# A change to a kernel

A Trainium2 kernel in raw Bass. Each change is traced through the code before it is run; then its result is given, and at the end why.

## The inputs

From the reference program:

~~~python
D_MODEL = 1024
BATCH = 1
SEQ = 512
DEPTH = 1
CHUNK = 64
EPS = 1e-6
D_RNN = 1024
RNN_BLOCKS = 8
RNN_BW = D_RNN // RNN_BLOCKS
CONV_W = 4
RG_C = 8.0
GLA_HEADS = 4
GLA_DK = 128
GLA_DV = 256
GLA_RANK = 16
GLA_TAU = 16.0
N_EXPERTS = 128
TOP_K = 8
D_EXPERT = 256
D_SHARED = 256
ROUTED_SCALE = 2.5
MOE_BLOCK = 64
IN_SPLITS = (D_RNN, D_RNN, GLA_HEADS * GLA_DK, GLA_HEADS * GLA_DK, GLA_HEADS * GLA_DV, GLA_HEADS * GLA_DV, GLA_RANK, D_MODEL, D_MODEL)
N_IN = 2 * D_RNN + 2 * GLA_HEADS * GLA_DK + 2 * GLA_HEADS * GLA_DV + GLA_RANK + 2 * D_MODEL
kernel_name = 'hybrid_rglru_gla_moe_adaln_encoder'
_drawn_inputs = setup_inputs
def setup_inputs(seed: int = 0) -> dict:
    key = jax.random.key(seed)
    ks = jax.random.split(key, 32)
    L, D = DEPTH, D_MODEL
    def nrm(k, shape, scale):
        return jax.random.normal(k, shape, jnp.float32) * scale
    def gain(k, shape):
        return 1.0 + 0.02 * jax.random.normal(k, shape, jnp.float32)
    a_pow = jax.random.uniform(ks[12], (L, D_RNN), jnp.float32, minval=0.9, maxval=0.999)
    a0 = a_pow ** (1.0 / RG_C)
    rg_lambda = jnp.log(a0) - jnp.log1p(-a0)
    return {
        'x': nrm(ks[0], (BATCH, SEQ, D), 1.0),
        'c': nrm(ks[1], (BATCH, D), 1.0),
        'ada_w': nrm(ks[2], (L, D, 6 * D), 0.5 * D ** -0.5),
        'ada_b': nrm(ks[3], (L, 6 * D), 0.02),
        'norm1_g': gain(ks[4], (L, D)),
        'w_in': nrm(ks[5], (L, D, N_IN), D ** -0.5),
        'conv_w': nrm(ks[6], (L, CONV_W, D_RNN), CONV_W ** -0.5),
        'conv_b': nrm(ks[7], (L, D_RNN), 0.02),
        'rg_wa': nrm(ks[8], (L, RNN_BLOCKS, RNN_BW, RNN_BW), RNN_BW ** -0.5),
        'rg_ba': nrm(ks[9], (L, D_RNN), 0.02),
        'rg_wx': nrm(ks[10], (L, RNN_BLOCKS, RNN_BW, RNN_BW), RNN_BW ** -0.5),
        'rg_bx': nrm(ks[11], (L, D_RNN), 0.02),
        'rg_lambda': rg_lambda,
        'gla_w_up': nrm(ks[13], (L, GLA_RANK, GLA_HEADS * GLA_DK), GLA_RANK ** -0.5),
        'gla_b_up': nrm(ks[14], (L, GLA_HEADS * GLA_DK), 0.02),
        'gla_norm_g': gain(ks[15], (L, GLA_HEADS, GLA_DV)),
        'w_branch_a': nrm(ks[16], (L, D_RNN, D), D_RNN ** -0.5),
        'w_branch_b': nrm(ks[17], (L, GLA_HEADS * GLA_DV, D), (GLA_HEADS * GLA_DV) ** -0.5),
        'w_out': nrm(ks[18], (L, D, D), D ** -0.5),
        'norm2_g': gain(ks[19], (L, D)),
        'router_w': nrm(ks[20], (L, D, N_EXPERTS), D ** -0.5),
        'router_b': nrm(ks[21], (L, N_EXPERTS), 0.01),
        'exp_w_gu': nrm(ks[22], (L, N_EXPERTS, D, 2 * D_EXPERT), D ** -0.5),
        'exp_w_down': nrm(ks[23], (L, N_EXPERTS, D_EXPERT, D), D_EXPERT ** -0.5),
        'shared_w_gu': nrm(ks[24], (L, D, 2 * D_SHARED), D ** -0.5),
        'shared_w_down': nrm(ks[25], (L, D_SHARED, D), D_SHARED ** -0.5),
        'final_g': gain(ks[26], (D,)),
    }
def setup_inputs(seed=0):
    import zlib
    import numpy as np
    out = dict(_drawn_inputs(seed))
    spreads = {}
    factors = {'norm1_g': 3.348,
     'rg_ba': 49.061,
     'rg_bx': 37.958,
     'gla_b_up': 7.915,
     'gla_norm_g': 22.325,
     'final_g': 7.63,
     'conv_b': 4.903,
     'norm2_g': 6.638,
     'router_b': 4.176}
    for name, (base, spread) in spreads.items():
        noise = np.random.default_rng([zlib.crc32(name.encode()), seed]).standard_normal(out[name].shape)
        drawn = base * np.exp(spread * noise) if base else spread * noise
        out[name] = __import__('jax').numpy.asarray(drawn.astype(out[name].dtype))
    for name, factor in factors.items():
        out[name] = (out[name] * factor).astype(out[name].dtype)
    return out
~~~

## The kernel

This version passes the check below. Parts that the changes do not touch are left out, as marked.

~~~python
from contextlib import ExitStack
import concourse.bass as bass
from concourse import mybir
ALU = mybir.AluOpType
ACT = mybir.ActivationFunctionType
F32 = mybir.dt.float32
F32R = mybir.dt.float32r
BF16 = mybir.dt.bfloat16
U32 = mybir.dt.uint32
AX_X = mybir.AxisListType.X
P = 128
T = 512
TT = T // P
D = 1024
KT = D // P
NC = 512
CHUNK = 64
NCHUNK = T // CHUNK
HEADS = 4
DK = 128
DV = 256
RANK = 16
RNN_BLOCKS = 8
CONV_W = 4
RG_C = 8.0
EPS = 1e-6
E = 128
TOP_K = 8
DE = 256
STREAMS = 2
W = P // STREAMS
PARTS = (T * TOP_K - E) // W + E
MOE_BLOCKS = -(-PARTS // STREAMS)
UNROLL, SPAN = 4, 4
SPANS = -(-MOE_BLOCKS // (UNROLL * SPAN))
AHEAD = 4
STEPS = SPANS * SPAN * UNROLL + 2 * UNROLL
STAGES = 6 - STREAMS
PAIRS = STREAMS // 2
BANK_STEPS = 5, 7, 1, 2
TILE_SLOTS = P * TOP_K + TOP_K
NO_ROW = 2 * T
TABLE = STREAMS * STEPS
WORDS = PAIRS * STEPS
SUM_GROUPS = 4
ROUTED_SCALE = 2.5
BANKS = 8
W_RX, W_RG, W_Q, W_K, W_V, W_OG, W_LR, W_GA, W_GB = 0, 1024, 2048, 2560, 3072, 4096, 5120, 5136, 6160
ADA_AFTER = {("yb", 0): (4, 5), ("ga", 0): (6,), ("ya", 0): (7,), ("ga", 1): (8, 9), ("out", 0): (10, 11)}
PIECES = 4
PK = KT // PIECES
SPLITS = 5
def plan():
    jobs = [("vectors", "dve"), (("shift", 1), "act")]
# ... lines 55 to 78 left out
    for gate, y in (("gb", "yb"), ("ga", "ya")):
        for n in range(2):
            jobs += [((gate, j), "act") for j in range(4 * n, 4 * n + 4)]
            jobs += [(("ada", i), "dve") for i in ADA_AFTER.get((gate, n), ())]
            jobs += [((y, j), "dve") for j in range(4 * n, 4 * n + 4)]
            jobs += [(("ada", i), "dve") for i in ADA_AFTER.get((y, n), ())]
    turned = lambda t: [(("u2T", t, g), "act") for g in range(2)]
    jobs += [(("out", 0, t), "dve") for t in range(TT)]
    jobs += [(("ada", i), "dve") for i in ADA_AFTER["out", 0]]
    jobs += [(("out", 1, 0), "dve"), (("out", 1, 1), "dve")] + turned(0)
    jobs += [(("out", 1, 2), "dve")] + turned(1)
    jobs += [(("out", 1, 3), "dve")] + turned(2) + turned(3)
    jobs += [("router", "act"), ("count", "dve"), ("rank", "dve"), ("loads", "dve"), ("pos", "dve"), ("bstart_col", "dve"), ("bstart_row", "dve"), ("table", "dve")]
    jobs += [(("sgu", m), ("act", "dve")[m % 2]) for m in range(4)]
    return jobs
def layer_program(nc, x, c, ada_w, ada_b, norm1_g, w_in, conv_w, conv_b, rg_wa, rg_ba, rg_wx, rg_bx,
                  rg_lambda, gla_w_up, gla_b_up, gla_norm_g, w_branch_a, w_branch_b, w_out, norm2_g,
                  router_w, router_b, exp_w_gu, exp_w_down, shared_w_gu, shared_w_down, final_g, out):
    jobs = plan()
    J = {name: n for n, (name, _) in enumerate(jobs)}
    emptied_by = [engine for _, engine in jobs]
    emptied_n = [emptied_by[:n + 1].count(emptied_by[n]) for n in range(len(jobs))]
    with ExitStack() as ctx:
        def sb(name, shape, dt=F32, where=ctx):
            return where.enter_context(nc.sbuf_tensor(name, shape, dt))
        def sem(name):
            return ctx.enter_context(nc.semaphore(name))
        psum = ctx.enter_context(nc.psum_tensor("psum", [P, BANKS, NC], F32))
        u2_dram = nc.dram_tensor("u2_rows", (T, D), F32, kind="Internal").ap()
        h_dram = nc.dram_tensor("h_rows", (T, D), F32, kind="Internal").ap()
        slot_dram = nc.dram_tensor("expert_rows", (TT * TILE_SLOTS + 2, D), F32, kind="Internal").ap()
# ... lines 110 to 183 left out
        u2T = ring[:, 1]
        sgu_w = ring[:, 0]
# ... lines 186 to 191 left out
        router = sb("router", [P, KT, E], F32, moe)
# ... lines 193 to 235 left out
        job_done = sem("job_done")
        act_emptied = sem("act_emptied")
        dve_emptied = sem("dve_emptied")
# ... lines 239 to 330 left out
        def bank(name):
            return psum[:, J[name] % BANKS, :]
        def wait_job(eng, name):
            eng.wait_ge(job_done, J[name] + 1)
        def wait_emptied(eng, name):
            n = J[name]
            eng.wait_ge(act_emptied if emptied_by[n] == "act" else dve_emptied, emptied_n[n])
        class Own:
            def __init__(self, eng, s):
                self.eng, self.s, self.n = eng, s, 0
            def __call__(self, ins):
                self.n += 1
                ins.then_inc(self.s, 1)
            def settle(self):
                self.eng.wait_ge(self.s, self.n)
# ... lines 346 to 358 left out
        C = {name: n for n, (name, _) in enumerate(chunks)}
        split_names = [name for name, _ in chunks if name[0] != "ada"]
        S = {name: n for n, name in enumerate(split_names)}
        def last_job(name):
            kind, n = name
            return (kind, n, TT - 1) if kind in ("v", "out") else (kind, 4 * n + 3)
        def raw(p):
            return ring[:, 0, PK * p:PK * p + PK]
        ACT_FULL = (0, 1, 2, 3, 4, 5)
        def full_of(k):
            return la[:, k] if k < 4 else (t1, t2)[k - 4] if k < 6 else tmp_tok[:, 0, (k - 6) * T:(k - 5) * T]
        def place_of(name, p):
            return (PIECES * S[name] + p) % SPLITS
        def split_hi(act, name, pieces=range(PIECES)):
            for p in pieces:
                act.wait_ge(piece_in[p], 16 * (C[name] + 1))
                before = PIECES * S[name] + p - SPLITS
                if before >= 0:
                    m, q = divmod(before, PIECES)
                    if q < PIECES - 1:
                        act.wait_ge(split_used, (PIECES - 1) * m + q + 1)
                    else:
                        wait_job(act, last_job(split_names[m]))
                act.activation(w_hi[:, place_of(name, p)], raw(p), ACT.Copy).then_inc(hi_ready, 1)
        def split_lo(dve, name, pieces=range(PIECES)):
            for p in pieces:
                at = place_of(name, p)
                dve.wait_ge(hi_ready, PIECES * S[name] + p + 1)
                dve.tensor_tensor(w_lo[:, at], raw(p), w_hi[:, at].bitcast(F32), ALU.subtract).then_inc(pieces_done, 1)
        expert_gu = exp_w_gu[0].rearrange("e (p k) f -> e p k f", k=KT)
        expert_dn = exp_w_down[0].rearrange("e (p j) n -> e p j n", j=2)
        slot_rows = [slot_dram[t * TILE_SLOTS:t * TILE_SLOTS + P * TOP_K].rearrange("(p r) d -> p r d", r=TOP_K) for t in range(TT)]
        def rows_of(s):
            return row_buffers[s % UNROLL]
        def slots_of(t):
            return slots[:, t % 3]
        STAGE0 = 2
        def staged(load, first, n):
            at = (load + STAGE0) % STAGES
            return stage[:, bass.ds(at, 1), first:first + n].rearrange("p o a n -> p (o a) n")
        def turns_of(eng, n):
            turns = []
            for j in range(PAIRS):
                word = eng.value_load(turn_words[0:1, bass.ds(PAIRS * n + j, 1)], min_val=0, max_val=256 * E + E)
                turns += [word % 256, word // 256]
            return turns
        x_rows = x[0].rearrange("(t p) d -> p t d", p=P)
        SMALL = 1 + 2 * TT
        VECS = 9
        IDX = J["table"] % BANKS
        X0, GU, HT, Y0 = [(IDX + n) % BANKS for n in BANK_STEPS]
        moe_bank = lambda n: psum[:, n, :]
        def live_blocks(eng, ask=True):
            live_n = eng.value_load(live_count[0:1, 0:1], min_val=1, max_val=MOE_BLOCKS)
            with eng.Fori(0, SPANS) as span:
                with eng.If(live_n > span * (SPAN * UNROLL)):
                    with eng.Fori(0, SPAN) as group:
                        i = span * SPAN + group
                        for s in range(UNROLL):
                            b = i * UNROLL + s
                            if not ask:
                                yield i, s, b
                                continue
                            with eng.If(live_n > b):
                                yield i, s, b
                    eng.nop()
        block = ctx.enter_context(nc.Block())
        @block.sync
        def _(sp):
# ... lines 428 to 449 left out
            sp.wait_ge(pieces_done, PIECES * len(chunks))
            sp.dma_start(sgu_w, k_major(shared_w_gu[0])).then_inc(shared_in[0], 16)
            wait_emptied(sp, ("out", 1, TT - 1))
            def gu_half(e, g):
                return expert_gu[bass.ds(e, 1), :, 4 * g:4 * g + 4].rearrange("o p k f -> p (o k f)")
            def dn_whole(e):
                return expert_dn[bass.ds(e, 1)].rearrange("o p j n -> p (o j n)")
# ... lines 457 to 476 left out
            for l in range(STAGES):
                if l == STAGES - STAGE0:
                    wait_job(sp, ("sgu", TT - 1))
                    sp.wait_ge(h_out, 16 * TT)
                    sp.wait_ge(u2_ready, TT + 1)
# ... lines 482 to 492 left out
            for s in range(UNROLL):
                sp.wait_ge(gathered[s], (live_n + AHEAD - 1 - s) // UNROLL * 16 + 16)
            sp.dma_start(row_a[:], final_g.rearrange("(o d) -> o d", o=1).broadcast_to([P, D])).then_inc(fg_in, 16)
            copies = sp.value_load(load_free[0:1, bass.ds(n_loads - 1, 1)], min_val=1, max_val=TABLE)
# ... lines 497 to 513 left out
        def _(pool):
            count = Own(pool, pool_own)
            def own(ins):
                count(ins)
                count.settle()
# ... lines 519 to 552 left out
            for s in range(2):
                pool.wait_ge(scattered[s], 16)
            wait_job(pool, "router")
            pool.memset(rows_of(1), 0.0).then_inc(xg_zero, 1)
            pool.wait_ge(u2_ready, TT + 1)
# ... lines 558 to 568 left out
            def step(n):
                if not isinstance(n, int) or n > 0:
                    pool.wait_ge(step_done, n)
                pool.tensor_tensor(step_word[:], ones[0:1, 0:1], ones[0:1, 0:1], ALU.mult).then_inc(step_done, 1)
            def gather(n, s, at):
                pool.wait_ge(idx_ready, n + 1)
                step(at)
                pool.indirect_dma_start(rows_of(s), None, u2_dram, bass.IndirectOffsetOnAxis(row_idx[:, s], 0),
                                        bounds_check=T - 1, oob_is_err=False).then_inc(gathered[s], 16)
            for n in range(AHEAD):
                gather(n, n, n)
            pool.wait_ge(tables_ready, 1)
            def move_down(n, qs=range(STREAMS)):
                if not isinstance(n, int) or n:
                    pool.wait_ge(y_psum, n + 3)
                turns = turns_of(pool, n)
                for q in qs:
                    with pool.If(turns[q] > 0):
                        pool.wait_ge(dn_in, turns[q] * 16)
                        pool.tensor_copy(w_now[:, q, 4:6], staged(turns[q] + STAGES - 1, 4, 2)).then_inc(dn_moved, 1)
            move_down(0)
            for i, s, b in live_blocks(pool):
                pool.wait_ge(xT_psum, b + 1)
                gather(b + AHEAD, s, 2 * b + AHEAD)
                move_down(b + 1)
                pool.wait_ge(y_ready, b + 3)
                pool.wait_ge(add_ready, b + 1)
                step(2 * b + AHEAD + 1)
                pool.indirect_dma_start(slot_dram, bass.IndirectOffsetOnAxis(add_idx[:, s % 2], 0), y_rows[:, s % 2], None,
                                        bounds_check=TT * TILE_SLOTS - 1, oob_is_err=False).then_inc(scattered[s % 2], 16)
        @block.scalar
        def _(act):
            own = Own(act, act_own)
            act.dma_start(vec_rows[CW:CW + 32, :], conv_w[0].rearrange("j (k p) -> (j k) p", p=P)).then_inc(rows_in, 16)
            for at, v in ((CB, conv_b), (BA, rg_ba), (BX, rg_bx), (LAM, rg_lambda)):
                act.dma_start(vec_rows[at:at + 8, :], v.rearrange("o (k p) -> (o k) p", p=P)).then_inc(rows_in, 16)
            act.dma_start(vec_rows[GN:GN + 8, :], gla_norm_g[0].rearrange("h (k p) -> (h k) p", p=P)).then_inc(rows_in, 16)
            wait_emptied(act, "vectors")
# ... lines 607 to 623 left out
            def u_parts(k):
                wait_emptied(act, ("xT", k))
                act.activation(uT_hi[:, k], xnT[:, k], ACT.Identity, bias=mod_cols[:, k:k + 1], scale=mod_cols[:, KT + k:KT + k + 1]).then_inc(u_hi, 1)
                if k in ACT_FULL:
                    act.activation(full_of(k), xnT[:, k], ACT.Identity, bias=mod_cols[:, k:k + 1], scale=mod_cols[:, KT + k:KT + k + 1]).then_inc(u_full, 1)
# ... lines 629 to 641 left out
            def v_part(n):
                for t in range(TT):
                    if t == TT - 1:
                        split_hi(act, (("v", 1), ("k", 0))[n])
                    wait_job(act, ("v", n, t))
                    act.activation(v_tok[:, t, n * NC:(n + 1) * NC], bank(("v", n, t)), ACT.Copy).then_inc(act_emptied, 1)
# ... lines 648 to 721 left out
            def head_hi(j):
                act.wait_ge(o_raw, j + 1)
                act.activation(o_hi[:, j], (t1, t2)[j % 2], ACT.Copy).then_inc(o_hi_ready, 1)
# ... lines 725 to 767 left out
            for j in range(KT):
# ... lines 769 to 772 left out
                if j == 6:
                    split_hi(act, ("out", 0), range(1, PIECES))
            act.dma_start(router[:], k_major(router_w[0])).then_inc(router_in, 16)
            split_hi(act, ("out", 1))
            wait_emptied(act, ("ada", 11))
            act.dma_start(bias_row[:], router_b.broadcast_to([P, E])).then_inc(router_in, 16)
            def row_root(t):
                act.wait_ge(h_res, TT + t + 1)
                act.activation(square, x_tok[:, t], ACT.Square, accum_out=stat[:, 4 + t:5 + t]).then_inc(sums2, 1)
                act.wait_ge(sums2, t + 1)
                act.activation(rstd[:, 4 + t:5 + t], stat[:, 4 + t:5 + t], ACT.Sqrt, bias=eps[:], scale=1.0 / D).then_inc(roots2, 1)
            def keep_turned(t):
                if t < TT - 1:
                    act.wait_ge(u2_ready, t + 1)
                    act.dma_start(u2_dram.rearrange("(t p) d -> p t d", p=P)[:, t], tmp_tok[:, t % 2]).then_inc(u2_out[t % 2], 16)
                for g in range(2):
                    wait_job(act, ("u2T", t, g))
                    act.activation(u2T[:, 4 * g:4 * g + 4, t * P:(t + 1) * P], bank(("u2T", t, g)).rearrange("p (k n) -> p k n", k=4), ACT.Copy).then_inc(act_emptied, 1)
                if t == TT - 1:
                    act.wait_ge(u2_ready, TT + 1)
                    act.dma_start(u2_dram.rearrange("(t p) d -> p t d", p=P)[:, t], tmp_tok[:, t % 2]).then_inc(u2_out[t % 2], 16)
# ... lines 794 to 801 left out
            keep_turned(3)
            wait_job(act, "router")
            act.activation(scores[:].rearrange("p t e -> p (t e)"), bank("router"), ACT.Sigmoid).then_inc(act_emptied, 1)
            def shared_gate(j):
                wait_job(act, ("sgu", 2 * j))
                act.activation(sgate[:, j], bank(("sgu", 2 * j)), ACT.Silu).then_inc(act_emptied, 1)
            act.wait_ge(u2_out[0], 32)
            shared_gate(0)
            def rows_turned(n, s):
                act.wait_ge(xT_psum, n + 1)
                act.activation(xT[:, s % 2].rearrange("p k n -> p (k n)"), psum[:, X0:X0 + 2, :].rearrange("p g n -> p (g n)"), ACT.Copy).then_inc(xT_ready, 1)
            def move_second(n, qs=range(STREAMS)):
                if not isinstance(n, int) or n:
                    act.wait_ge(gu_used, 2 * n)
                turns = turns_of(act, n)
                for q in qs:
                    with act.If(turns[q] > 0):
                        act.wait_ge(gu_in[1], turns[q] * 16)
                        act.activation(w_now[:, q, 2:4], staged(turns[q] + STAGES - 1, 2, 2), ACT.Copy).then_inc(gu_moved[1], 1)
            def silu(n):
                act.wait_ge(gu_used, 2 * n + 2)
                if not isinstance(n, int) or n:
                    act.wait_ge(h_ready, n)
                act.activation(gate_h, moe_bank(GU)[:, 0:DE], ACT.Silu).then_inc(silu_done, 1)
            act.nop().then_inc(y_ready, 2)
            rows_turned(0, 0)
            act.wait_ge(tables_ready, 1)
            shared_gate(1)
            rows_turned(1, 1)
            move_second(0)
            silu(0)
            move_second(1)
            for i, s, b in live_blocks(act):
                rows_turned(b + 2, s)
                act.wait_ge(hT_psum, b + 1)
                act.activation(hT.rearrange("p j n -> p (j n)"), moe_bank(HT)[:, 0:2 * P], ACT.Copy).then_inc(hT_ready, 1)
                silu(b + 1)
                move_second(b + 2)
                act.wait_ge(w_ready, b + 1)
                act.wait_ge(scattered[s % 2], (2 * i + s // 2) * 16 + 16)
# ... lines 842 to 849 left out
        def _(dve):
# ... lines 851 to 867 left out
            def ada_row(i, row):
                wait_job(dve, ("ada", i))
                tt(row, bank(("ada", i)), row, ALU.add).then_inc(dve_emptied, 1)
            dve.wait_ge(c_ready, 1)
            def sum_rows(src, landed, acc, ks=range(KT)):
                for k in ks:
                    if k % 4 == 0:
# ... lines 875 to 884 left out
            def scale_cols(h):
                wait_job(dve, ("scale", h))
                at = mod_cols[:, KT + 4 * h:KT + 4 * h + 4]
                tt(at, bank(("scale", h))[:, 0:4], vec[:, AB + KT + 4 * h:AB + KT + 4 * h + 4], ALU.add).then_inc(dve_emptied, 1)
                wait_emptied(dve, ("scale", h))
                stt(at, at, 1.0, vec[:, N1 + 4 * h:N1 + 4 * h + 4], ALU.add, ALU.mult).then_inc(cols_ready, 1)
                dve.wait_ge(cols_ready, h + 1)
            def u_lo(k):
                if k in ACT_FULL:
                    dve.wait_ge(u_full, k + 1)
                dve.wait_ge(u_hi, k + 1)
                tt(uT_lo[:, k], full_of(k), uT_hi[:, k].bitcast(F32), ALU.subtract).then_inc(u_split, 1)
# ... lines 897 to 992 left out
            def gate_half(n):
                dve.wait_ge(scan_done, 4 * n + 4)
                for j in range(4 * n, 4 * n + 4):
                    wait_emptied(dve, ("rg", j))
                    tt(hgT[:, j], hgT[:, j], gate_rg[:, j], ALU.mult).then_inc(gated, 1)
# ... lines 998 to 1015 left out
            def head_lo(j):
                dve.wait_ge(o_hi_ready, j + 1)
                tt(o_lo[:, j], (t1, t2)[j % 2], o_hi[:, j].bitcast(F32), ALU.subtract).then_inc(o_split, 1)
# ... lines 1019 to 1057 left out
            def merged_lo(j):
                dve.wait_ge(m_hi, j + 1)
                tt(uT_lo[:, j], mT[:, j], uT_hi[:, j].bitcast(F32), ALU.subtract).then_inc(m_split, 1)
            def merge(j):
                wait_emptied(dve, ("ga", j))
                wait_job(dve, ("ya", j))
                if j:
                    dve.wait_ge(m_ready, j)
                tt(t1, bank(("ya", j)), tmpT[:, j % 4], ALU.mult).then_inc(dve_emptied, 1)
                wait_emptied(dve, ("ya", j))
                tt(mT[:, j], mT[:, j], t1, ALU.add).then_inc(m_ready, 1)
# ... lines 1069 to 1094 left out
            def out_rows(n, t):
                wait_job(dve, ("out", n, t))
                if n or t:
                    dve.wait_ge(h_res, TT * n + t)
                tt(out_part, bank(("out", n, t)), g1_row[:, n], ALU.mult).then_inc(dve_emptied, 1)
                wait_emptied(dve, ("out", n, t))
                tt(x_tok[:, t, n * NC:(n + 1) * NC], x_tok[:, t, n * NC:(n + 1) * NC], out_part, ALU.add).then_inc(h_res, 1)
            def normed_rows(t):
                dve.wait_ge(roots2, t + 1)
                own(dve.reciprocal(rstd[:, 4 + t:5 + t], rstd[:, 4 + t:5 + t]))
                own.settle()
                if t >= 2:
                    wait_job(dve, ("u2T", t - 2, 1))
                    dve.wait_ge(u2_out[t % 2], 16 * (t // 2))
                for part in ((slice(0, D),) if t < TT - 1 else (slice(0, NC), slice(NC, D))):
                    own(stt(tmp_tok[:, t % 2, part], x_tok[:, t, part], rstd[:, 4 + t:5 + t], row_a[:, part], ALU.mult, ALU.mult))
                    own.settle()
                    tt(tmp_tok[:, t % 2, part], tmp_tok[:, t % 2, part], mods[:, 2:4].rearrange("p a n -> p (a n)")[:, part], ALU.add).then_inc(u2_ready, 1)
# ... lines 1113 to 1131 left out
            dve.wait_ge(router_in, 32)
            wait_emptied(dve, "router")
            own(tt(sel[:], scores[:], bias_row[:].unsqueeze(1).broadcast_to([P, TT, E]), ALU.add))
            own.settle()
# ... lines 1136 to 1142 left out
            def shared_up(j):
                wait_job(dve, ("sgu", 2 * j + 1))
                wait_emptied(dve, ("sgu", 2 * j))
                tt(shT[:, j], sgate[:, j], bank(("sgu", 2 * j + 1)), ALU.mult).then_inc(dve_emptied, 1)
            dve.wait_ge(mask_ready, 1)
            own(tt(w_left, scores[:], mask_b[:], ALU.mult))
            dve.wait_ge(xg_zero, 1)
            own(ts(id_cols[:, 0:1], place_col[:], 1.0, None, ALU.subtract))
            own(ts(id_cols[:, 1:2], place_col[:], -1.0, 1.0, ALU.mult, ALU.add))
            wait_job(dve, "count")
            own(dve.tensor_copy(n_col[:, 0:1], bank("count")[:, 0:1]))
            stt(value_row, bank("count")[:, P:2 * P], float(P), iota_row[:], ALU.mult, ALU.subtract).then_inc(dve_emptied, 1)
            own.settle()
            wait_emptied(dve, "count")
            own(stt(value_col, n_col[:, 0:1], float(P), place_col[:], ALU.mult, ALU.subtract))
            own(ts(n_col[:, 16:16 + T // W], block_start[:, 0:T // W], n_col[:, 0:1], None, ALU.is_lt))
# ... lines 1159 to 1176 left out
            ts(upto_b, iota_row[:], key_col, 0.0, ALU.subtract, ALU.is_gt).then_inc(key_ready, 1)
            wait_job(dve, "rank")
            own(ts(spare_row, bank("rank")[:, 0:P], -2.0, spare_col, ALU.mult, ALU.add))
            own.settle()
            stt(key_row, bank("rank")[:, 0:P], 2.0, spare_row, ALU.mult, ALU.min).then_inc(dve_emptied, 1)
            wait_emptied(dve, "rank")
            ts(before_b, key_row, key_col, None, ALU.is_gt).then_inc(order_ready, 1)
            wait_job(dve, "loads")
            own(dve.memset(load_expert[:, E:E + STAGES].bitcast(F32), 0.0))
            own(dve.tensor_copy(load_expert[:, 0:E], bank("loads")[0:1, 0:E]))
            dve.tensor_copy(load_free, bank("loads")[0:1, E:2 * E]).then_inc(dve_emptied, 1)
            own.settle()
            wait_emptied(dve, "loads")
            dve.nop().then_inc(loads_ready, 1)
            own(dve.tensor_reduce(w_sum[:], w_left, AX_X, ALU.add))
# ... lines 1192 to 1194 left out
            ts(w_sum[:], w_sum[:], ROUTED_SCALE, None, ALU.mult).then_inc(w_part, 1)
            wait_job(dve, "pos")
            dve.tensor_copy(slot[:].rearrange("p t e -> p (t e)"), bank("pos")).then_inc(dve_emptied, 1)
            wait_job(dve, "bstart_col")
            own(ts(first_part, bank("bstart_col")[:, 0:1], float(W), None, ALU.mult))
            own(tt(end_part, bank("bstart_col")[:, 0:1], n_parts, ALU.add))
            ts(all_parts, bank("bstart_col")[:, 1:2], float(W), None, ALU.mult).then_inc(dve_emptied, 1)
            own.settle()
            wait_emptied(dve, "bstart_col")
            own(ts(end_part, end_part, float(W), None, ALU.mult))
            ts(over[:, 0], block_start[:], first_part, None, ALU.is_ge).then_inc(over_ready, 1)
            own.settle()
            ts(over[:, 1], block_start[:], end_part, None, ALU.is_ge).then_inc(over_ready, 1)
            wait_job(dve, "bstart_row")
            ts(sel[:, 0], bank("bstart_row")[:, 0:E], float(W), 1.0, ALU.mult, ALU.add).then_inc(dve_emptied, 1)
            wait_emptied(dve, "bstart_row")
            own(ts(live_row, block_start[0:1, :], n_col[0:1, 9:10], None, ALU.is_lt))
            own(dve.tensor_tensor_scan(w3[:, 3].rearrange("p t e -> p (t e)"), mask_b[:].rearrange("p t e -> p (t e)"),
# ... lines 1213 to 1216 left out
            own(dve.tensor_copy(live_count[:], n_col[0:1, 10:11]))
            wait_job(dve, "table")
            dve.tensor_copy(expert_row, bank("table")[0:1, 0:TABLE]).then_inc(dve_emptied, 1)
            own.settle()
            wait_emptied(dve, "table")
            own(stt(expert_words, by_pair(expert_row, 1), float(E), by_pair(expert_row, 0), ALU.mult, ALU.add))
            own(tt(slot[:], slot[:], sel[:, 0:1].broadcast_to([P, TT, E]), ALU.add))
# ... lines 1224 to 1229 left out
            def pick_rows(n):
                chosen = []
                for j in range(PAIRS):
                    word = dve.value_load(expert_words[0:1, bass.ds(PAIRS * n + j, 1)], min_val=0, max_val=E * E - 1)
                    chosen += [word % E, word // E]
                if not isinstance(n, int) or n:
                    dve.wait_ge(idx_psum, n)
                for q in range(STREAMS):
                    ts(rel[:, :, q:q + 1], slot[:, :, bass.ds(chosen[q], 1)], block_start[:, bass.ds(STREAMS * n + q, 1)], None, ALU.subtract).then_inc(rel_ready, 1)
                for q in range(STREAMS):
                    dve.tensor_copy(pick_cols[:, :, q, 2:6], w3[:, :, :, bass.ds(chosen[q], 1)].rearrange("p w t o -> p t (w o)")).then_inc(pick_ready, 1)
                dve.wait_ge(rel_ready, STREAMS * n + STREAMS)
                tt(pick.rearrange("p t (q w) -> p t q w", q=STREAMS), iota_row[:, 0:W].unsqueeze(1).unsqueeze(1).broadcast_to([P, TT, STREAMS, W]),
                   rel[:].unsqueeze(3).broadcast_to([P, TT, STREAMS, W]), ALU.is_equal).then_inc(pick_ready, 1)
            def find_rows(n, s):
                dve.wait_ge(idx_psum, n + 1)
                dve.tensor_copy(got[:, s, 0:6], moe_bank(IDX)[:, 0:6]).then_inc(found, 1)
                dve.wait_ge(found, n + 1)
                stt(row_idx[:, s], got[:, s, 0:1], float(NO_ROW), got[:, s, 1:2], ALU.add, ALU.add).then_inc(idx_ready, 1)
            def move_first(n, qs=range(STREAMS)):
                if not isinstance(n, int) or n:
                    dve.wait_ge(gu_used, 2 * n - 1)
                turns = turns_of(dve, n)
                for q in qs:
                    with dve.If(turns[q] > 0):
                        dve.wait_ge(gu_in[0], turns[q] * 16)
                        dve.tensor_copy(w_now[:, q, 0:2], staged(turns[q] + STAGES - 1, 0, 2)).then_inc(gu_moved[0], 1)
            def gated_up(n):
                dve.wait_ge(silu_done, n + 1)
                if not isinstance(n, int) or n:
                    dve.wait_ge(hT_psum, n)
                tt(h_tok, gate_h, moe_bank(GU)[:, DE:2 * DE], ALU.mult).then_inc(h_ready, 1)
# ... lines 1262 to 1281 left out
            pick_rows(0)
            find_rows(0, 0)
            pick_rows(1)
            tables()
            find_rows(1, 1)
            pick_rows(2)
            shared_up(0)
            find_rows(2, 2)
            pick_rows(3)
            find_rows(3, 3)
            pick_rows(AHEAD)
            move_first(0)
            shared_up(1)
            gated_up(0)
            move_first(1)
            for i, s, b in live_blocks(dve):
                dve.wait_ge(idx_ready, b + 1)
                dve.wait_ge(y_ready, b + 1)
                stt(row_w[:, s % 2:s % 2 + 1], got[:, s, 2:3], got[:, s, 3:4], got[:, s, 4:5], ALU.add, ALU.add).then_inc(w_ready, 1)
                dve.wait_ge(scattered[s % 2], (2 * i + s // 2) * 16 + 16)
                stt(add_idx[:, s % 2], row_idx[:, s], float(TOP_K), got[:, s, 5:6], ALU.mult, ALU.add).then_inc(add_ready, 1)
                dve.wait_ge(w_ready, b + 1)
                dve.wait_ge(add_ready, b + 1)
                find_rows(b + AHEAD, s)
                pick_rows(b + AHEAD + 1)
                gated_up(b + 1)
                move_first(b + 2)
            def normed(t):
                dve.wait_ge(roots3, t + 1)
                own(dve.reciprocal(rstd[:, t:t + 1], rstd[:, t:t + 1]))
                own.settle()
                stt(h_back[:, t], h_back[:, t], rstd[:, t:t + 1], row_a[:], ALU.mult, ALU.mult).then_inc(out_ready, 1)
# ... lines 1314 to 1335 left out
        def _(pe):
            def start_job(name):
                n = J[name]
                if n >= BANKS:
                    wait_emptied(pe, jobs[n - BANKS][0])
            def end_job(ins):
                ins.then_inc(job_done, 1)
            def product(name, lhs, rhs, dst=None, tiles=KT):
                start_job(name)
                dst = bank(name) if dst is None else dst
                for k in range(tiles):
                    mm = pe.matmul(dst, lhs(k), rhs(k), start=(k == 0), stop=(k == tiles - 1))
                end_job(mm)
            def turn(name, src, tiles):
                start_job(name)
                for i, k in enumerate(tiles):
                    mm = pe.transpose(bank(name)[:, i * P:(i + 1) * P], src(k), ident[:])
                end_job(mm)
# ... lines 1354 to 1371 left out
            def feature_major(name, acts_hi=uT_hi, acts_lo=uT_lo):
                split_jobs(name, [(name[0], j) for j in range(4 * name[1], 4 * name[1] + 4)], acts_hi, acts_lo, False)
            def token_major(name, names, first=0, acts_ready=None):
                split_jobs(name, names, uT_hi, uT_lo, True, first, acts_ready)
            def ada_product(i, acc):
                start_job(("ada", i))
                pe.wait_ge(pieces_done, PIECES * C[("ada", i)] + PIECES)
                end_job(pe.matmul(bank(("ada", i)), ones[:], acc, start=True, stop=True))
# ... lines 1380 to 1385 left out
            def shift_columns(g):
                name = ("shift", 1 + g)
                start_job(name)
                if g == 0:
                    pe.matmul(bank(name)[:, 0:4], ident[:], vec[:, AB + 4:AB + KT], start=True, stop=False)
                else:
                    pe.matmul(bank(name)[:, 0:4], ident[:], zeros[:, 0:4], start=True, stop=False)
                pe.wait_ge(shift_in[1][g], 16)
                for k in range(4 * g, 4 * g + 4):
                    for j in range(4):
                        mm = pe.matmul(bank(name)[:, j:j + 1], shift_w[:, 1, k, j * P:(j + 1) * P], c_col[:, k:k + 1], start=False, stop=(k % 4 == 3 and j == 3))
                end_job(mm)
# ... lines 1398 to 1407 left out
            def columns(name, n, acc):
                pe.wait_ge(row_sum, n)
                start_job(name)
                for j in range(4):
                    mm = pe.matmul(bank(name)[:, j:j + 1], acc[:, j * P:(j + 1) * P], ones[:, 0:1], start=True, stop=True)
                end_job(mm)
# ... lines 1414 to 1486 left out
                    for i in ADA_AFTER.get((y, n), ()):
                        ada_product(i, la[:, i % 2])
            token_major(("out", 0), [("out", 0, t) for t in range(TT)], acts_ready=m_split)
            for i in ADA_AFTER["out", 0]:
                ada_product(i, la[:, i % 2])
            def turn_u2(t):
                for g in range(2):
                    pe.wait_ge(u2_ready, t + 1 + (g if t == TT - 1 else 0))
                    turn(("u2T", t, g), lambda k: tmp_tok[:, t % 2, k * P:(k + 1) * P], range(4 * g, 4 * g + 4))
            def shared_product(t, ks):
                at = (t // 2 + 2 * (t % 2)) * P
                if ks[0] == 0:
                    start_job(("sgu", t))
                for k in ks:
                    mm = pe.matmul(bank(("sgu", t)), sgu_w[:, k, at:at + P], u2T[:, k], start=(k == 0), stop=(k == KT - 1))
                if ks[-1] == KT - 1:
                    end_job(mm)
            def route(t):
                wait_emptied(pe, ("u2T", t, 1))
                for k in range(KT):
                    mm = pe.matmul(bank("router")[:, t * E:(t + 1) * E], u2T[:, k, t * P:(t + 1) * P], router[:, k], start=(k == 0), stop=(k == KT - 1))
                return mm
            token_major(("out", 1), [("out", 1, 0), ("out", 1, 1)])
            turn_u2(0)
            token_major(("out", 1), [("out", 1, 2)], first=2)
            turn_u2(1)
            token_major(("out", 1), [("out", 1, 3)], first=3)
            turn_u2(2)
            pe.wait_ge(router_in, 32)
            start_job("router")
            for t in range(TT - 1):
                route(t)
            turn_u2(3)
            end_job(route(3))
            pe.wait_ge(shared_in[0], 16)
            shared_product(0, range(5))
            pe.wait_ge(mask_ready, 1)
            start_job("count")
            for t in range(TT):
                pe.matmul(bank("count")[:, 0:1], mask_b[:, t], ones_b[:, 0:1], start=(t == 0), stop=(t == TT - 1))
            for t in range(TT):
                mm = pe.matmul(bank("count")[:, P:2 * P], ones_b[:], mask_b[:, t], start=(t == 0), stop=(t == TT - 1))
            end_job(mm)
            pe.wait_ge(less_ready, 1)
            product("rank", lambda k: ones_b[:], lambda k: less_b, dst=bank("rank")[:, 0:P], tiles=1)
            shared_product(0, range(5, 6))
            pe.wait_ge(key_ready, 2)
            start_job("loads")
            pe.matmul(bank("loads")[0:1, 0:E], id_cols[:, 0:1], load_b, start=True, stop=True)
            end_job(pe.matmul(bank("loads")[0:1, E:2 * E], id_cols[:, 2:3], upto_b, start=True, stop=True))
            start_job("pos")
            for t in range(TT):
                for i in range(t + 1):
                    mm = pe.matmul(bank("pos")[:, t * E:(t + 1) * E], tri[:] if i == t else ones_b[:], mask_b[:, i], start=(i == 0), stop=(i == t))
            end_job(mm)
            pe.wait_ge(nb_ready, 1)
            pe.wait_ge(order_ready, 1)
            start_job("bstart_col")
            pe.matmul(bank("bstart_col")[:, 0:1], before_b, nb_rep[:, 0:1], start=True, stop=True)
            end_job(pe.matmul(bank("bstart_col")[:, 1:2], nb_rep[:], ones_b[:, 0:1], start=True, stop=True))
            product("bstart_row", lambda k: nb_rep[:], lambda k: before_b, dst=bank("bstart_row")[:, 0:E], tiles=1)
            shared_product(0, range(6, KT - 1))
            pe.wait_ge(over_ready, 2)
            product("table", lambda k: id_cols[:, k:k + 1], lambda k: over[:, k], dst=bank("table")[0:1, 0:TABLE], tiles=2)
            shared_product(0, range(KT - 1, KT))
            shared_product(1, range(6))
            def find(n):
                pe.wait_ge(pick_ready, (STREAMS + 1) * (n + 1))
                if not isinstance(n, int) or n:
                    pe.wait_ge(idx_ready, n)
                for t in range(TT):
                    for q in range(STREAMS):
                        at = slice(q * W, q * W + W)
                        mm = pe.matmul(moe_bank(IDX)[at, 0:6], pick[:, t, at], pick_cols[:, t, q], start=(t == 0), stop=(t == TT - 1))
                mm.then_inc(idx_psum, 1)
            def turn_rows(n, s, uses):
                pe.wait_ge(gathered[s], uses)
                if not isinstance(n, int) or n:
                    pe.wait_ge(xT_ready, n)
                for k in range(KT):
                    mm = pe.transpose(moe_bank(X0 + k // 4)[:, (k % 4) * P:(k % 4 + 1) * P], rows_of(s)[:, bass.ds(k, P, KT)], ident[:])
                mm.then_inc(xT_psum, 1)
            def gate_up(n, s, copies):
                pe.wait_ge(xT_ready, n + 1)
                for g in range(2):
                    pe.wait_ge(gu_moved[g], copies)
                    for k in range(4 * g, 4 * g + 4):
                        for q in range(STREAMS):
                            at = slice(q * W, q * W + W)
                            mm = pe.matmul(moe_bank(GU)[at, :], xT[:, s % 2, k, at], gu_part(q, k), start=(k == 0), stop=(k == KT - 1))
                    mm.then_inc(gu_used, 1)
            pe.nop().then_inc(y_psum, 3)
            find(0)
            shared_product(1, range(6, KT))
            shared_product(2, range(3))
            find(1)
            shared_product(2, range(3, 7))
            find(2)
            shared_product(2, range(7, KT))
            wait_emptied(pe, "router")
            wait_emptied(pe, "bstart_row")
            turn_rows(0, 0, 16)
            shared_product(3, range(KT))
            turn_rows(1, 1, 16)
            find(3)
            pe.wait_ge(tables_ready, 1)
            gate_up(0, 0, pe.value_load(copies_thru[0:1, 0:1], min_val=1, max_val=TABLE))
            wait_emptied(pe, ("sgu", 1))
            wait_emptied(pe, ("sgu", 2))
            for i, s, b in live_blocks(pe):
                copies = pe.value_load(copies_thru[0:1, bass.ds(b, 1)], min_val=1, max_val=TABLE)
                after = pe.value_load(copies_thru[0:1, bass.ds(b + 1, 1)], min_val=1, max_val=TABLE)
                turn_rows(b + 2, (s + 2) % UNROLL, 16 * (i + (s + 2) // UNROLL) + 16)
                pe.wait_ge(h_ready, b + 1)
                for j in range(2):
                    mm = pe.transpose(moe_bank(HT)[:, j * P:(j + 1) * P], h_tok[:, bass.ds(j, P, 2)], ident[:])
                mm.then_inc(hT_psum, 1)
                find(b + AHEAD)
                gate_up(b + 1, s + 1, after)
                pe.wait_ge(hT_ready, b + 1)
                pe.wait_ge(dn_moved, copies)
                pe.wait_ge(y_ready, b + 2)
                for g in range(2):
                    for j in range(2):
                        for q in range(STREAMS):
                            at = slice(q * W, q * W + W)
                            mm = pe.matmul(moe_bank(Y0 + g)[at, :], hT[:, j, at], dn_part(q, j, g), start=(j == 0), stop=(j == 1))
                mm.then_inc(y_psum, 1)
            live_n = pe.value_load(live_count[0:1, 0:1], min_val=1, max_val=MOE_BLOCKS)
            pe.wait_ge(y_ready, live_n + 2)
            pe.wait_ge(xT_ready, live_n + 2)
            pe.wait_ge(idx_ready, live_n + AHEAD)
            pe.wait_ge(h_ready, live_n + 1)
            pe.wait_ge(dve_emptied, emptied_by.count("dve"))
            pe.wait_ge(shared_in[1], 16)
            def shared_down(t):
                for n in range(2):
                    for j in range(2):
                        pe.matmul(psum[:, 2 * t + n, :], shT[:, j, t * P:(t + 1) * P], sdown_w[:, j, n * NC:(n + 1) * NC], start=(j == 0), stop=False)
# ... lines 1626 to 1636 left out
_INS = ["x", "c", "ada_w", "ada_b", "norm1_g", "w_in", "conv_w", "conv_b", "rg_wa", "rg_ba", "rg_wx", "rg_bx",
        "rg_lambda", "gla_w_up", "gla_b_up", "gla_norm_g", "w_branch_a", "w_branch_b", "w_out", "norm2_g",
        "router_w", "router_b", "exp_w_gu", "exp_w_down", "shared_w_gu", "shared_w_down", "final_g"]
def kernel(**inputs):
# ... lines 1641 to 1646 left out
    for name in _INS:
        a = _np.ascontiguousarray(inputs[name])
        arrays[f"in_{name}"] = a
        args.append(nc.dram_tensor(f"in_{name}", a.shape, _mybir.dt.from_np(a.dtype), kind="ExternalInput").ap())
    result = nc.dram_tensor("result", (1, T, D), _mybir.dt.float32, kind="ExternalOutput").ap()
# ... lines 1652 to 1655 left out
~~~

## The check

Each version is built for the chip and then run in the instruction-level simulator with its race detector on. The run must end, and the outputs must be finite and agree with the reference within bounds. A version can fail by a data race, a semaphore race, a deadlock, NaN or inf, wrong values, a read of memory that it has not written, or a refusal by the build. The simulator fills memory that was never written with NaN and refuses most reads of bytes that still belong to an earlier tile.

## Change 1, to the kernel above

~~~diff
--- before.py
+++ after.py
@@ -575,7 +575,7 @@
                 step(at)
                 pool.indirect_dma_start(rows_of(s), None, u2_dram, bass.IndirectOffsetOnAxis(row_idx[:, s], 0),
                                         bounds_check=T - 1, oob_is_err=False).then_inc(gathered[s], 16)
-            for n in range(AHEAD):
+            for n in range(AHEAD - 1):
                 gather(n, n, n)
             pool.wait_ge(tables_ready, 1)
             def move_down(n, qs=range(STREAMS)):
@@ -587,6 +587,7 @@
                         pool.wait_ge(dn_in, turns[q] * 16)
                         pool.tensor_copy(w_now[:, q, 4:6], staged(turns[q] + STAGES - 1, 4, 2)).then_inc(dn_moved, 1)
             move_down(0)
+            gather(AHEAD - 1, AHEAD - 1, AHEAD - 1)
             for i, s, b in live_blocks(pool):
                 pool.wait_ge(xT_psum, b + 1)
                 gather(b + AHEAD, s, 2 * b + AHEAD)
@@ -827,8 +828,8 @@
             rows_turned(0, 0)
             act.wait_ge(tables_ready, 1)
             shared_gate(1)
+            move_second(0)
             rows_turned(1, 1)
-            move_second(0)
             silu(0)
             move_second(1)
             for i, s, b in live_blocks(act):
@@ -1288,9 +1289,9 @@
             shared_up(0)
             find_rows(2, 2)
             pick_rows(3)
+            move_first(0)
             find_rows(3, 3)
             pick_rows(AHEAD)
-            move_first(0)
             shared_up(1)
             gated_up(0)
             move_first(1)
@@ -1493,14 +1494,16 @@
                 for g in range(2):
                     pe.wait_ge(u2_ready, t + 1 + (g if t == TT - 1 else 0))
                     turn(("u2T", t, g), lambda k: tmp_tok[:, t % 2, k * P:(k + 1) * P], range(4 * g, 4 * g + 4))
-            def shared_product(t, ks):
-                at = (t // 2 + 2 * (t % 2)) * P
-                if ks[0] == 0:
-                    start_job(("sgu", t))
-                for k in ks:
-                    mm = pe.matmul(bank(("sgu", t)), sgu_w[:, k, at:at + P], u2T[:, k], start=(k == 0), stop=(k == KT - 1))
-                if ks[-1] == KT - 1:
-                    end_job(mm)
+            shared_left = [(m, k) for m in range(TT) for k in range(KT)]
+            def shared_products(n):
+                for _ in range(n):
+                    m, k = shared_left.pop(0)
+                    at = (m // 2 + 2 * (m % 2)) * P
+                    if k == 0:
+                        start_job(("sgu", m))
+                    mm = pe.matmul(bank(("sgu", m)), sgu_w[:, k, at:at + P], u2T[:, k], start=(k == 0), stop=(k == KT - 1))
+                    if k == KT - 1:
+                        end_job(mm)
             def route(t):
                 wait_emptied(pe, ("u2T", t, 1))
                 for k in range(KT):
@@ -1519,7 +1522,7 @@
             turn_u2(3)
             end_job(route(3))
             pe.wait_ge(shared_in[0], 16)
-            shared_product(0, range(5))
+            shared_products(5)
             pe.wait_ge(mask_ready, 1)
             start_job("count")
             for t in range(TT):
@@ -1527,9 +1530,10 @@
             for t in range(TT):
                 mm = pe.matmul(bank("count")[:, P:2 * P], ones_b[:], mask_b[:, t], start=(t == 0), stop=(t == TT - 1))
             end_job(mm)
+            shared_products(1)
             pe.wait_ge(less_ready, 1)
             product("rank", lambda k: ones_b[:], lambda k: less_b, dst=bank("rank")[:, 0:P], tiles=1)
-            shared_product(0, range(5, 6))
+            shared_products(1)
             pe.wait_ge(key_ready, 2)
             start_job("loads")
             pe.matmul(bank("loads")[0:1, 0:E], id_cols[:, 0:1], load_b, start=True, stop=True)
@@ -1545,11 +1549,10 @@
             pe.matmul(bank("bstart_col")[:, 0:1], before_b, nb_rep[:, 0:1], start=True, stop=True)
             end_job(pe.matmul(bank("bstart_col")[:, 1:2], nb_rep[:], ones_b[:, 0:1], start=True, stop=True))
             product("bstart_row", lambda k: nb_rep[:], lambda k: before_b, dst=bank("bstart_row")[:, 0:E], tiles=1)
-            shared_product(0, range(6, KT - 1))
+            shared_products(3)
             pe.wait_ge(over_ready, 2)
             product("table", lambda k: id_cols[:, k:k + 1], lambda k: over[:, k], dst=bank("table")[0:1, 0:TABLE], tiles=2)
-            shared_product(0, range(KT - 1, KT))
-            shared_product(1, range(6))
+            shared_products(7)
             def find(n):
                 pe.wait_ge(pick_ready, (STREAMS + 1) * (n + 1))
                 if not isinstance(n, int) or n:
@@ -1577,18 +1580,18 @@
                     mm.then_inc(gu_used, 1)
             pe.nop().then_inc(y_psum, 3)
             find(0)
-            shared_product(1, range(6, KT))
-            shared_product(2, range(3))
+            shared_products(4)
             find(1)
-            shared_product(2, range(3, 7))
+            shared_products(4)
             find(2)
-            shared_product(2, range(7, KT))
+            shared_products(1)
             wait_emptied(pe, "router")
             wait_emptied(pe, "bstart_row")
             turn_rows(0, 0, 16)
-            shared_product(3, range(KT))
+            shared_products(2)
+            find(3)
+            shared_products(4)
             turn_rows(1, 1, 16)
-            find(3)
             pe.wait_ge(tables_ready, 1)
             gate_up(0, 0, pe.value_load(copies_thru[0:1, 0:1], min_val=1, max_val=TABLE))
             wait_emptied(pe, ("sgu", 1))
~~~

### Trace

1. Hunks in diff order.
 - Pool: the opening gathers run for n = 0..2, and `gather(3, 3, 3)` moves behind `move_down(0)`. It touches `row_buffers[3]`, `idx_ready`, `step_done`, `gathered[3]`, `dn_in`, `w_now[:, q, 4:6]`, `dn_moved`.
 - Scalar: `move_second(0)` moves ahead of `rows_turned(1, 1)`. It touches `gu_in[1]`, `w_now[:, q, 2:4]`, `xT_psum`, `xT`.
 - Vector: `move_first(0)` moves ahead of `find_rows(3, 3)` and `pick_rows(AHEAD)`. It touches `gu_in[0]`, `w_now[:, q, 0:2]`, `got`, `pick`.
 - PE: `shared_product(t, ks)` becomes `shared_products(n)`, which pops (m, k) pairs from one list. It touches the `("sgu", m)` banks and `job_done`.
 - PE call sites: 5; a new 1 after `count`; 1 after `rank`; 3 after `bstart_row`; 7 after `table`; 4 after `find(0)`; 4 after `find(1)`; 1 after `find(2)`; 2 after `turn_rows(0)`; then `find(3)`; then 4; then `turn_rows(1)`.

2. Pool. Can `gather(3)` hang behind `move_down(0)`? For n = 0 there is no `y_psum` wait. The turns of block 0 name at most loads 1 and 2 for the two streams. The SP queue takes l = 0 and l = 1 before the branch `l == STAGES - STAGE0` (l = 2) that waits for the last `sgu`. Those loads therefore need nothing from gather 3, as far as the printed part shows (lines 482 to 492 are left out). `step(3)` waits `step_done` >= 3, which steps 0, 1 and 2 supply. The first use of rows 3 is `turn_rows(b + 2, ...)` at b = 1, behind `gathered[3]` >= 16. In trip b = 0 the next step is at = 4, still in sequence.

3. Scalar. `move_second(0)` waits only for `gu_in[1]` of loads 1 or 2, and `tables_ready` already precedes it. Does PE need `rows_turned(1)` first? `gate_up(0)` waits `xT_ready` >= 1, which `rows_turned(0, 0)` gives. `rows_turned(1)` needs `turn_rows(1)`, which waits `xT_ready` >= 1 only. No cycle appears.

4. Vector. `tables()` comes earlier on the queue than `move_first(0)`, so `turn_words` is written; its body is left out. The wait on `gu_in[0]` is again for load 1 or 2. PE's `find(3)` needs `pick_ready` >= 12, given by `pick_rows(3)` before the move, and `idx_ready` >= 3 from `find_rows(2, 2)`. `find_rows(3)` then waits `idx_psum` >= 4. The chain goes forward. The first PE read of `w_now` is in `gate_up(0)`, behind `gu_moved[g]`.

5. PE total: 5+1+1+3+7+4+4+1+2+4 = 32 = TT * KT, so the list is emptied exactly and every pair is issued once. The running totals are 5, 6, 7, 10, 17, 21, 25, 26, 28, 32.

6. Starts. With r = J["router"], count is r+1, rank r+2, loads r+3, pos r+4, bstart_col r+5, bstart_row r+6, table r+7, and sgu 0..3 are r+8..r+11. `start_job(("sgu", 0))` waits for router emptied. sgu 1 starts at item 9, inside the group of 3, and waits for count emptied; DVE does that before it makes the later rank and key inputs. sgu 2 starts at item 17, inside the 7, and waits for rank emptied. sgu 3 starts at item 25, after `find(1)`, and waits for loads emptied. Those evacuations all precede `pick_rows` on DVE. No start deadlocks.

7. Ends. `wait_job` is `eng.wait_ge(job_done, J[name] + 1)`, so increments must come in job order. Where do items 8, 16, 24 and 32 fall? Item 8 is (0, 7). The totals before `table` are 5, 6, 7, then 10, so item 8 lies in `shared_products(3)`, ahead of `product("table", ...)`. Before the change the groups were `range(5)`, `range(5, 6)` and `range(6, KT - 1)`, seven items, and k = 7 was issued only after `table`.

8. Values. After `bstart_row`, `job_done` is r+7. The group of 3 issues (0, 7), whose `end_job` makes it r+8, then (1, 0) and (1, 1). Only afterwards does PE wait `over_ready` >= 2 and write bank (r+7) % 8 for `table`, making it r+9. DVE's `wait_job(dve, "table")` asks for J+1 = r+8. The sgu 0 increment meets it, before any `table` matmul.

9. Does another line order the DVE read behind the write? The reader is `dve.tensor_copy(expert_row, bank("table")[0:1, 0:TABLE])`. DVE waits before it are `wait_job` for `bstart_row` (r+7), `wait_emptied` for `bstart_row`, and own settles; lines 1213 to 1216 are left out, and the printed PE code has no other signal between the `table` matmuls and their `job_done` increment. In the other direction, `over_ready` orders DVE's two `over` writes before the PE matmul, not the later `expert_row` read. The two-tile product writes `bank("table")[0:1, 0:TABLE]` and DVE reads the same bytes: unordered write against read. The Trainium skill's PSUM page also says that TensorE writing and VectorE reading one bank and quadrant at once is a collision that the chip does not arbitrate, so a semaphore has to keep them apart.

10. Could it be a semaphore race instead? All `job_done` increments belong to PE matmuls, and the Trainium skill's TensorE page says that matmuls complete in program order. The r+8 increment is thus always sgu 0's; the wait is unambiguous but names the wrong job. The fault is in the data.

11. Would stale data show first? If DVE arrives early it reads what the bank's previous user left (job r-1, `("u2T", 3, 1)`), which is finite, and `expert_words` would be wrong. DVE has a scan over 512 elements and more to do, so the copy may well run late and get right values; the missing order remains either way.

12. Remaining ends. Item 16 falls in the 7 after `table`, item 24 before `find(2)`, item 32 before `turn_rows(1)`. Waits for sgu 0 ask for r+9, now met by the `table` increment, after sgu 0 is complete: harmless. sgu 1, 2 and 3 keep their numbers.

13. `find(3)` ahead of `turn_rows(1)` writes bank IDX behind `idx_ready` >= 3 and reads `pick` behind `pick_ready` >= 12. X0 covers the banks of pos and bstart_col; `wait_emptied(pe, "bstart_row")` still precedes both turns.

14. Weighing. The moves on Pool, Scalar and Vector close. The one fault is the early `end_job` of sgu 0, which releases DVE's `table` read before PE's write. It holds on every schedule as a missing order, while wrong values need unlucky timing. The forecast is a data race on the `table` PSUM bank.

Verdict before the run: it fails with a data race (chance of passing: 4 in 100).

### Result

The version failed with a data race.

~~~text
PsumBankConflict: PSUM bank conflict (core 0): DVE READ(psum) and the earlier PE WRITE(psum) both use PSUM bank 3, partitions 0-31, and nothing orders them: the earlier instruction is PE instruction #2275 and engine DVE is only synchronized with PE instructions through #2271.
Prior Instruction I-7165 :  PE Matmult out=[dt.float32@psum_set+1536:[[4096, 1], [1, 208]]] in=[dt.bfloat16@over_set+208:[[416, 128], [1, 208]], dt.bfloat16@id_cols_set+1:[[4, 128], [1, 1]]] start_tensor_calc=False stop_tensor_calc=True tile_size=(128, 32) tile_position=(0, 0)  update:S[job_done]++1
Current Instruction I-3507 : DVE TensorCopy wait:S[job_done]>=172 out=[dt.float32@rows_set:[[1024, 1], [1, 208]]] in=[dt.float32@psum_set+1536:[[4096, 1], [1, 208]]]  update:S[dve_emptied]++1
~~~

## Trying a fix

Steps 7 to 9 found this: PSUM bank 3 holds `table`, I-3507 is DVE's `expert_row` copy with `job_done` >= 172, and I-7165 is PE's second `table` matmul, #2275. At most seven shared items may precede `table`; trimming two groups keeps work in every gap.

~~~diff
--- before.py
+++ after.py
@@ -1523,5 +1523,5 @@
             end_job(route(3))
             pe.wait_ge(shared_in[0], 16)
-            shared_products(5)
+            shared_products(4)
             pe.wait_ge(mask_ready, 1)
             start_job("count")
@@ -1550,8 +1550,8 @@
             end_job(pe.matmul(bank("bstart_col")[:, 1:2], nb_rep[:], ones_b[:, 0:1], start=True, stop=True))
             product("bstart_row", lambda k: nb_rep[:], lambda k: before_b, dst=bank("bstart_row")[:, 0:E], tiles=1)
-            shared_products(3)
+            shared_products(1)
             pe.wait_ge(over_ready, 2)
             product("table", lambda k: id_cols[:, k:k + 1], lambda k: over[:, k], dst=bank("table")[0:1, 0:TABLE], tiles=2)
-            shared_products(7)
+            shared_products(10)
             def find(n):
                 pe.wait_ge(pick_ready, (STREAMS + 1) * (n + 1))
~~~

The totals before `table` become 4, 5, 6 and 7, so pair (0, 7) and its `end_job` follow the `table` increment, and `job_done` >= 172 names the right job again. The group of 10 restores 17, and all later totals still end at 32. The remaining risk is that the earlier `move_first(0)` or `move_second(0)` meets memory shared with live data in left-out allocations, which the first fault could have hidden. Chance of passing: 88 in 100.

The patched version passed the check.

The patch cures the fault: the run confirms that seven products before `table` restore the order, with the Pool, Scalar and Vector moves kept; it was not run on a chip. No wait is added. It gives up one product before the `mask_ready` wait and two before the `over_ready` wait; three more now stand ahead of `find(0)`. The trim from 5 to 4 only keeps a product in the last gap and was not tested alone.

## Why change 1 failed

The deciding rule is in the code: `wait_job` tests one counter, so jobs must end on PE in `plan()` order. Before the change, `shared_product(0, range(KT - 1, KT))` stood after `table` and kept the numbers in order. A chip has the same missing order: stale expert numbers or, by the Trainium skill's PSUM page, an unarbitrated collision if the accesses overlap. How often either would happen was not measured.

The trace in hindsight. The forecast of the trace was right. Steps 7 to 9 decided it, with r = 164.

One step is false. Step 3 says `turn_rows(1)` "waits `xT_ready` >= 1 only"; it also waits `gathered[1]` >= 16. `gather(1, 1, 1)` still precedes `move_down(0)` on Pool, so nothing hangs.

Step 2's load numbers rest on the left-out `tables` body and on lines 482 to 492; step 4 also leans on `tables`. The patched version keeps the moves on Pool, Scalar and Vector and passes, which settles those doubts for the check. Step 11's question, whether DVE would really read early, stays open for a chip.

To carry over. When work that ends a numbered job is moved across another job's issue, recount the shared completion counter: its increments must come in the order of the job list, because a wait for n is met by whichever job ends n-th. If the list is reordered to match, recompute every bank derived from a job's index and the waits that guard its reuse.
